# A change to a kernel

A Trainium2 kernel in raw Bass. Each change is traced through the code before it is run; then its result is given, and at the end why.

## The inputs

From the reference program:

~~~python
D_MODEL = 1024
BATCH = 1
SEQ = 256
DEPTH = 2
GRID_W = 64
CTX_LEN = 256
N_HEADS = D_MODEL // 128
HEAD_DIM = 64
V_DIM = 2 * HEAD_DIM
QK_WIDTH = N_HEADS * 2 * HEAD_DIM
V_WIDTH = N_HEADS * V_DIM
F_GROUPS = 4
F_WIDTH = D_MODEL // 2
F_GROUP_DIM = F_WIDTH // F_GROUPS
IN_WIDTH = 2 * QK_WIDTH + V_WIDTH + F_WIDTH
Q_BLOCK = 128
ROPE_THETA = 10000.0
ROPE_AXIS_DIM = HEAD_DIM // 2
ROPE_HALF = ROPE_AXIS_DIM // 2
ATTN_SCALE = HEAD_DIM ** -0.5
N_EXPERTS = 16
N_GROUPS = 4
EXPERTS_PER_GROUP = N_EXPERTS // N_GROUPS
TOP_K = 2
D_EXPERT = D_MODEL // 2
EPS = 1e-6
kernel_name = "hybrid_diffattn_fourier_groupmoe_dit"
_drawn_inputs = setup_inputs
def setup_inputs(seed: int = 0) -> dict:
    key = jax.random.key(seed)
    ks = jax.random.split(key, 24)
    f32 = jnp.float32
    L, D = DEPTH, D_MODEL
    nrm = lambda k, shape, s: jax.random.normal(k, shape, f32) * s
    return {
        "x": nrm(ks[0], (BATCH, SEQ, D), 1.0),
        "c": nrm(ks[1], (BATCH, D), 1.0),
        "ctx": nrm(ks[2], (BATCH, CTX_LEN, D), 1.0),
        "c_ctx": nrm(ks[3], (D,), 1.0),
        "w_ada": nrm(ks[4], (L, D, 6 * D), 0.5 * D ** -0.5),
        "b_ada": nrm(ks[5], (L, 6 * D), 0.02),
        "g_norm1": 1.0 + nrm(ks[6], (L, D), 0.02),
        "w_in": nrm(ks[7], (L, D, IN_WIDTH), D ** -0.5),
        "lam_qk": nrm(ks[8], (L, 4, HEAD_DIM), 0.1),
        "g_subln": 1.0 + nrm(ks[9], (L, V_DIM), 0.02),
        "w_attn_out": nrm(ks[10], (L, V_WIDTH, D), V_WIDTH ** -0.5),
        "w_four_out": nrm(ks[11], (L, F_WIDTH, D), F_WIDTH ** -0.5),
        "w_gate": nrm(ks[12], (L, D, 2 * D), D ** -0.5),
        "b_gate": nrm(ks[13], (L, 2 * D), 0.02),
        "w_out": nrm(ks[14], (L, D, D), D ** -0.5),
        "g_norm2": 1.0 + nrm(ks[15], (L, D), 0.02),
        "w_router": nrm(ks[16], (D, N_EXPERTS), D ** -0.5),
        "b_router": nrm(ks[17], (N_EXPERTS,), 0.01),
        "w_e_gate": nrm(ks[18], (L, N_EXPERTS, D, D_EXPERT), D ** -0.5),
        "w_e_up": nrm(ks[19], (L, N_EXPERTS, D, D_EXPERT), D ** -0.5),
        "w_e_down": nrm(ks[20], (L, N_EXPERTS, D_EXPERT, D), D_EXPERT ** -0.5),
        "g_final": 1.0 + nrm(ks[21], (D,), 0.02),
    }
def setup_inputs(seed=0):
    import zlib
    import numpy as np
    out = dict(_drawn_inputs(seed))
    spreads = {}
    factors = {'g_norm1': 4.028, 'lam_qk': 3.019, 'g_subln': 3.098, 'b_gate': 4.179, 'g_final': 2.75}
    for name, (base, spread) in spreads.items():
        noise = np.random.default_rng([zlib.crc32(name.encode()), seed]).standard_normal(out[name].shape)
        drawn = base * np.exp(spread * noise) if base else spread * noise
        out[name] = __import__('jax').numpy.asarray(drawn.astype(out[name].dtype))
    for name, factor in factors.items():
        out[name] = (out[name] * factor).astype(out[name].dtype)
    return out
~~~

## The kernel

This version passes the check below. Parts that the changes do not touch are left out, as marked.

~~~python
import math
from contextlib import ExitStack
import numpy as np
import concourse.bass as bass
from concourse import mybir
F32 = mybir.dt.float32
F32R = mybir.dt.float32r
I32 = mybir.dt.int32
U32 = mybir.dt.uint32
ACT = mybir.ActivationFunctionType
ALU = mybir.AluOpType
AX = mybir.AxisListType
P = 128
D = 1024
KT = D // P
T = 512
SEQ = 256
DEPTH = 2
HEADS = 8
HD = 64
# ... lines 21 to 26 left out
ATT_SCALE = HD ** -0.5
BIG = 3.0e38
CK = 2
CW = 512
# ... lines 31 to 38 stand in the diff
V_BADA, V_G1, V_G2, V_BG, V_SUB, V_GF, V_C = 0, 48, 56, 64, 80, 81, 89
V_ROWS = 105
C_ID, C_ONE, C_TRI = 0, 128, 256
C_RC, C_RS = 384, 640
# ... lines 43 to 46 left out
C_COLS = 2332
def constants():
# ... lines 49 to 55 left out
    axis, half, j = d // 32, (d % 32) // 16, d % 16
# ... lines 57 to 71 left out
    for k in range(4):
        t[:, C_TOK + 2 * k:C_TOK + 2 * k + 2] = (k * P + p)[:, None]
    return t.astype(np.float32)
def steps_of(layer):
# ... lines 76 to 93 stand in the diff
    es = ExitStack()
    base = -(-nc.sbuf_base // 64) * 64
    at = [base]
    def place(nbytes):
        o = at[0]
        at[0] += -(-nbytes // 32) * 32
        assert at[0] <= nc.sbuf_usable_end, (at[0], nc.sbuf_usable_end)
        return o
    def view(name, shape, dt, offset):
        return nc.alloc_sbuf_tensor_at(name, shape, dt, offset=offset)
    KB = 1024
    o_raw, o_hi, o_lo = place(RAW * 4 * KB), place(SPL * 4 * KB), place(SPL * 4 * KB)
    raw = view("w_raw", [P, RAW, CK, CW], F32, o_raw)
# ... lines 107 to 109 left out
    rX, rH, rQ, rV, rG = place(16 * KB), place(32 * KB), place(32 * KB), place(16 * KB), place(32 * KB)
    X = view("x_feat", [P, KT, T], F32, rX)
# ... lines 112 to 147 left out
    hT32 = view("he32", [P, KE, P], F32, rV + 10 * KB)
    G = view("g_four", [P, KT, T], F32, rG)
    GA = view("g_attn", [P, KT, T], F32, rG + 16 * KB)
    Y = view("dft_y", [P, 2, FG, 2, 2 * P], F32, rG + 16 * KB)
    rt = view("rope_t", [P, 2, SEQ], F32, rG + 16 * KB)
    tok0 = view("tok0", [P, 4, D], F32, rG)
    y1 = view("y1", [P, 4, D], F32, rG)
# ... lines 155 to 161 stand in the diff
        return view(name, shape, dt, place(int(np.prod(shape[1:])) * 4))
    vrow = view("vrow", [P, P], F32, rV)
    vrow1 = view("vrow1", [P, P], F32, rV + KB)
    vec = [small(f"vec{i}", [P, V_ROWS]) for i in range(DEPTH)]
    mod = [small(f"mod{i}", [P, 48, 2]) for i in range(DEPTH)]
# ... lines 167 to 174 stand in the diff
    warmed = small("warmed", [P, 1])
    lamv = view("lamv", [P, 4 * DEPTH, HD], F32, rV + 2 * KB)
    lprod = view("lprod", [P, 2 * DEPTH, HD], F32, rV + 4 * KB)
    lsum = small("lsum", [P, 2 * DEPTH])
    lexp = small("lexp", [P, 2 * DEPTH])
    nlam = small("nlam", [P, DEPTH])
    gsub = small("gsub", [P, 1])
# ... lines 182 to 226 left out
    ps = es.enter_context(nc.psum_tensor("ps", [P, 8, 512], F32))
# ... lines 228 to 232 left out
    def sem(name):
        return es.enter_context(nc.semaphore(name))
    def per_layer(*names):
        return [[sem(f"{name}_{i}") for i in range(DEPTH)] for name in names]
    raw_in = [sem(f"raw_in{i}") for i in range(RAW)]
    hi_ready, lo_ready, w_used = sem("hi_ready"), sem("lo_ready"), sem("w_used")
    cst_in, cst2_in, tok_in, small_in = sem("cst_in"), sem("cst2_in"), sem("tok_in"), sem("small_in")
    vec_in = [sem("vec0_in"), sem("vec1_in")]
    filled, pad_out = sem("filled"), sem("pad_out")
# ... lines 242 to 249 stand in the diff
    x_kept, x_back, roped, z_hi = per_layer("x_kept", "x_back", "roped", "z_hi")
    lam_in, lam_s, lam_e = sem("lam_in"), sem("lam_s"), sem("lam_e")
    a_s, a_neg, a_exp, a_comb, a_tr, a_trc, a_pv, a_oc = (
        sem(f"a_{k}") for k in ("s", "neg", "exp", "comb", "tr", "trc", "pv", "oc"))
# ... lines 254 to 256 left out
    picked, e_ids, fetching = sem("picked"), sem("e_ids"), sem("fetching")
    e_in = [sem("e_in_a"), sem("e_in_b")]
    e_xt, e_xh, e_xl, e_sig, e_gu, e_he, e_ht, e_hh, e_hl, e_ya, e_yd = (
        sem(f"e_{k}") for k in ("xt", "xh", "xl", "sig", "gu", "he", "ht", "hh", "hl", "ya", "yd"))
    f_go, f_in, f_dn, f_out, f_pe, f_act, f_dve = per_layer("f_go", "f_in", "f_dn", "f_out", "f_pe", "f_act", "f_dve")
    y_in = [sem(f"y_in{t}") for t in range(4)]
# ... lines 263 to 269 stand in the diff
    tiles = [[0, 1, 2, 3], [2, 3]]
    items = [[(h, q) for h in range(HEADS) for q in tiles[i]] for i in range(DEPTH)]
    first_item = [0, len(items[0])]
    keys = lambda q: SEQ if q < 2 else T
    def w_chunk(w, k0, n0):
# ... lines 275 to 290 stand in the diff
        exp0.append(n)
        n += NE * EXP_CHUNKS
# ... lines 293 to 300 stand in the diff
        owner.append(by)
    dft = [[(s, g) for s in range(i, 2) for g in range(FG)] for i in range(DEPTH)]
    for k in range(KT):
        add_tile(("x0", k), "act" if k % 2 else "dve")
    add_tile(("vec", 0), "dve")
    for i in range(DEPTH):
        add_tile((i, "n1"), "act")
        if i == 0:
            add_tile(("ada", 0), "dve")
            add_tile(("vec", 1), "dve")
        for s in steps_of(i):
            if i == 0 and s in ADA_TURN:
                add_tile(("ada", ADA_TURN[s]), "dve")
# ... lines 314 to 338 left out
                add_tile(("last", k), "act" if k % 2 else "dve")
    finish = {key: plan[(key[0], "WO", 1, 3)] + 0.5 if key[1:] == ("n2",) else t for key, t in plan.items()}
    done_at, signals = {}, 0
    for key in sorted(plan, key=finish.get):
        i = key[0]
        if key[1:] and key[1] in ("F", "GF", "WF", "QK", "V", "GA", "WA", "WO") and key[3] % 4 == 3:
            last = 3 if key[1] != "WF" else 1 + 2 * (key[3] // 4)
# ... lines 346 to 349 left out
    def bank(key):
        return ps[:, plan[key] % BANKS, :]
# ... lines 352 to 362 left out
        eng.wait_ge(*emptied(plan[key]))
    def wait_all_emptied(eng, key):
        for by, s_ in (("act", free_act), ("dve", free_dve)):
# ... lines 366 to 378 stand in the diff
        return 2 * SPL if in_experts(n) else SPL
    def whi(n):
        r = n % ring(n)
        return (whi4 if r < SPL else whi8)[:, r % SPL, :, :]
    def wlo(n):
# ... lines 384 to 396 stand in the diff
        return pe.matmul(acc, sl, mh, start=False, stop=last, skip_group_check=True)
    def turned(t, cap):
        return t[:, :, :].rearrange("p (b k) t -> p b k t", k=4)[:, :, :, 0:cap]
    def turned_ps(b0, nb, cap):
        return ps[:, b0:b0 + nb, 0:4 * cap].rearrange("p b (k t) -> p b k t", k=4)
    def spread(ap, shape):
        return ap.to_broadcast(shape)
    def load_vectors(eng, i):
        rows = [(V_C, c[0], 8), (V_C + 8, c_ctx, 8), (V_BADA, b_ada[i], 48), (V_G1, g_norm1[i], 8),
                (V_G2, g_norm2[i], 8), (V_BG, b_gate[i], 16), (V_SUB, g_subln[i], 1), (V_GF, g_final, 8)]
        for r, src, k in rows:
            eng.dma_start((vrow, vrow1)[i][r:r + k, :], src.rearrange("(k p) -> k p", p=P)).then_inc(vec_in[i], 16)
    block = es.enter_context(nc.Block())
    @block.sync
    def _(sp):
        sp.dma_start(cst[:, 0:C_TRI], consts[:, 0:C_TRI]).then_inc(cst_in, 16)
# ... lines 413 to 426 stand in the diff
                    k, cc = (ch % 2, ch // 2) if w is w_e_down else (ch, 0)
                    load(sp, n + ch, w_chunk(w[i, e], CK * k, CW * cc), it, 24)
            for e in range(2):
                weights(nb + 8 * e, w_e_gate, e)
                weights(nb + 8 * e + 4, w_e_up, e)
            with sp.Fori(0, NE // 2 - 1) as it:
# ... lines 433 to 438 left out
            sp.wait_ge(rt_loc[i], 1)
            over = sp.value_load(most[0:1, 0:1], min_val=0, max_val=T)
            nt = len(tiles[i])
            with sp.If(over > CAP[i]):
                sp.wait_ge(lo_ready, exp0[i] + NE * EXP_CHUNKS)
                with sp.Fori(0, NE) as e:
                    first = sp.value_load(starts[0:1, bass.ds(e, 1)], min_val=0, max_val=2 * T)
                    for r in range(nt):
                        k = e * nt + r
                        sp.wait_ge(f_go[i], k + 1)
                        sp.dma_start(xg[:, 0, :], hsort[bass.ds(first + r * P, P), :]).then_inc(f_in[i], 16)
# ... lines 450 to 452 left out
                        sp.wait_ge(f_pe[i], k * 4 + 2)
                        sp.dma_start(raw[:, 0:4, :, :].rearrange("p s k n -> p (s k n)").rearrange("p (k n) -> p k n", n=D),
                                     w_e_down[i, e].rearrange("(k p) n -> p k n", p=P)).then_inc(f_dn[i], 16)
                        sp.wait_ge(f_dve[i], k * 5 + 5)
                        sp.dma_start(ybuf[bass.ds(first + r * P, P), :], ytile[:, 0, :]).then_inc(f_out[i], 16)
                        sp.wait_ge(f_out[i], (k + 1) * 16)
                        sp.sem_inc(f_go[i], 1)
        for t in range(2):
            sp.wait_ge(out_ready, t + 1)
            sp.dma_start(out[0, t * P:(t + 1) * P, :], outt[:, t, :]).then_inc(out_done, 16)
# ... lines 463 to 469 stand in the diff
        pool.dma_start(lamv[:, :, :], lam_qk.rearrange("(a l) m d -> a (l m) d", a=1)
                       .to_broadcast([P, 4 * DEPTH, HD])).then_inc(lam_in, 16)
        pool.dma_start(wr[:, :, :], w_router.rearrange("(k p) n -> p k n", p=P)).then_inc(small_in, 16)
        pool.dma_start(brb[:, :], b_router.rearrange("(a n) -> a n", a=1).to_broadcast([P, NE])).then_inc(small_in, 16)
        pool.wait_ge(filled, 3)
# ... lines 475 to 477 left out
        for i in range(DEPTH):
            wait_all_emptied(pool, (i, "n1"))
            pool.wait_ge(roped[i], 1)
            pool.dma_start(xkeep, X[:, :, :].rearrange("p k t -> p (k t)")).then_inc(x_kept[i], 16)
            pool.wait_ge(x_kept[i], 16)
            pool.wait_ge(a_oc, first_item[i] + len(items[i]))
            pool.dma_start(X[:, :, :].rearrange("p k t -> p (k t)"), xkeep).then_inc(x_back[i], 16)
# ... lines 485 to 539 left out
    def _(pe):
        def turn_vectors(i, src):
            take_tile(pe, ("vec", i))
            pe.wait_ge(vec_in[i], 16 * 8)
            pe.transpose(bank(("vec", i))[:, 0:V_ROWS], src[0:V_ROWS, :], ident[0:V_ROWS, 0:V_ROWS]).then_inc(tile_done, 1)
        pe.wait_ge(cst_in, 16)
        pe.wait_ge(tok_in, 32)
        for k in range(KT):
            take_tile(pe, ("x0", k))
            for t in range(4):
# ... lines 550 to 570 stand in the diff
            if ks[0] == 0:
                take_tile(pe, key)
            for k in ks:
                pe.wait_ge(n_sq, o + k + 1)
                m = pe.matmul(bank(key)[:, c0:T], ones, sq[:, k % 2, c0:T], start=k == 0, stop=k == KT - 1)
                m.then_inc(n_squ if k < KT - 1 else tile_done, 1)
        def by_weights(n, ch, keys_, c0, moving, chunks):
            pe.wait_ge(lo_ready, n + 1)
            for k in range(CK):
                kt = CK * ch + k
# ... lines 581 to 588 left out
            m.then_inc(w_used, 1)
        def by_tokens(n, ch, keys_):
            pe.wait_ge(lo_ready, n + 1)
            for k in range(CK):
                kt = CK * ch + k
# ... lines 594 to 601 left out
            m.then_inc(w_used, 1)
        def dft_channels(i):
            for s, g in dft[i]:
# ... lines 605 to 607 left out
                for t in range(2):
                    c0 = s * SEQ + t * P
# ... lines 610 to 622 left out
        def attention(i):
            wait_all_emptied(pe, (i, "GA", 1, 3))
            pe.wait_ge(roped[i], 2 * HEADS)
            pe.wait_ge(ada_rows, 3)
            its, f = items[i], first_item[i]
            for j in range(len(its) + 3):
# ... lines 629 to 647 left out
                if t >= 0:
# ... lines 649 to 653 left out
                    for k in range(nk):
                        m = pe.matmul(ps[:, 6 + t % 2, 0:P], AT[:, t % 2, k * P:(k + 1) * P],
                                      V[:, k, h * P:(h + 1) * P], start=k == 0, stop=k == nk - 1, skip_group_check=True)
                    m.then_inc(a_pv, 1)
            for h in range(HEADS):
                pe.wait_ge(o_nrm[i], h + 1)
                take_tile(pe, (i, "OT", h))
                for q in tiles[i]:
# ... lines 662 to 673 stand in the diff
            c0 = col0[i]
            if i:
                norm_sum(f"n1_{i}", (i, "n1"), 0)
            else:
                pe.wait_ge(cst2_in, 16)
            for (s, ch), n in place_of[i].items():
                kind = s[0]
                if (s, ch) == (("GF", 0), 0):
                    dft_channels(i)
                if (s, ch) == (("GF", 1), 0):
# ... lines 684 to 697 stand in the diff
                elif kind == "V":
                    by_tokens(n, ch, [(i, "V", s[1], t) for t in range(4)])
                elif kind == "WA":
                    if (s[1], ch) == (0, 0):
                        attention(i)
                    if s[1] == 0:
                        pe.wait_ge(ot_l[i], CK * (ch + 1))
                    by_weights(n, ch, [(i, "WA", s[1], t) for t in range(4)], c0, (OThi, OTlo), 4)
                elif kind == "WO":
                    if s[1] == 0:
                        pe.wait_ge(m_l[i], CK * (ch + 1))
                    by_weights(n, ch, [(i, "WO", s[1], t) for t in range(4)], c0, (Hhi, Hlo), 4)
                else:
                    if kind == "F":
# ... lines 712 to 717 stand in the diff
            take_tile(pe, key)
            for k in range(KT):
                pe.wait_ge(n_hf, KT * (2 * i + 1) + k + 1)
                m = pe.matmul(bank(key)[0:NE, c0:T], wr[:, k, :], h2T[:, k, c0:T], start=k == 0, stop=k == KT - 1)
# ... lines 722 to 762 left out
            def into_hidden(n, e, m_, it=None):
# ... lines 764 to 768 left out
                for ch in range(4):
                    pe.wait_ge(lo_ready, scaled(n + ch + 1, it, 24))
                    for k in range(CK):
                        kt = CK * ch + k
# ... lines 773 to 780 left out
            def down(n, e, it=None):
# ... lines 782 to 784 left out
                for ch in range(4):
                    pe.wait_ge(lo_ready, scaled(n + ch + 1, it, 24))
                    for k in range(CK):
                        kt = CK * (ch % 2) + k
# ... lines 789 to 812 left out
            if i == DEPTH - 1:
                for k in range(KT):
                    key = ("last", k)
                    take_tile(pe, key)
                    for f in range(4 * (k % 2), 4 * (k % 2) + 4):
                        src = (X[:, f, SEQ:SEQ + P], X[:, f, SEQ + P:T], spread(mod[1][:, 40 + f, 0:1], [P, P]),
# ... lines 819 to 859 left out
    def _(act):
        act.wait_ge(filled, 3)
        norm_tile = {"n1_0": (0, "n1"), "n2_0": (0, "n2"), "n1_1": (1, "n1"), "n2_1": (1, "n2")}
        def warm(func):
            act.activation(warmed[:, :], epst[:, :], func)
        def norm_squares(name, c0, ready, ks=range(KT)):
            o = KT * norms[name]
            if ks[0] == 0:
                warm(ACT.Sqrt)
            for k in ks:
                wait_emptied(act, ready(k))
                if k >= 2:
                    act.wait_ge(n_squ, o - norms[name] + k - 1)
                act.activation(sq[:, k % 2, c0:T], X[:, k, c0:T], ACT.Square).then_inc(n_sq, 1)
        def norm_rms(name, c0):
# ... lines 875 to 881 stand in the diff
                if split and k >= 2:
                    act.wait_ge(n_lo, os + k - 1)
                dst = hf[:, k % 2] if split else h2T[:, k]
                for a_, b_, s in [p for p in streams if p[0] >= c0]:
                    kw = {"bias": bias(k, s)} if bias else {}
                    m = act.activation(dst[:, a_:b_], xn[:, k % 2, a_:b_], ACT.Identity, scale=scale(k, s), **kw)
                m.then_inc(n_hf, 1)
# ... lines 889 to 904 stand in the diff
                b = 4 * s[1] + t
                if kind == "WA":
                    act.wait_ge(m_f[i], b + 1)
                    act.activation(Hhi[:, b, c0:T], G[:, b, c0:T], ACT.Copy).then_inc(m_h[i], 1)
                    continue
                wait_tile(act, key)
                if kind == "F":
# ... lines 912 to 919 left out
                else:
# ... lines 921 to 923 left out
                    m = act.activation((GA if kind == "GA" else G)[:, b, c0:T], bank(key)[:, c0:T], ACT.Sigmoid,
                                       bias=vec[i][:, off:off + 1])
                m.then_inc(free_act, 1)
        def attention(i):
# ... lines 928 to 930 left out
            for j in range(len(its) + 4):
                if j == len(its):
                    warm(ACT.Sqrt)
                if j < len(its):
# ... lines 935 to 938 left out
                    for m_ in range(2):
                        act.activation(E[:, b, m_, 0:keys(q)], ps[:, 2 * b + m_, 0:keys(q)], ACT.Exp,
                                       bias=aneg[:, b, m_:m_ + 1], scale=ATT_SCALE,
                                       accum_out=asum[:, b, m_:m_ + 1]).then_inc(a_exp, 1)
                t = j - 2
                if 0 <= t < len(its):
# ... lines 945 to 948 left out
                    act.activation(AT[:, b, 0:keys(q)], ps[:, 4 + b, 0:keys(q)], ACT.Copy).then_inc(a_trc, 1)
# ... lines 950 to 959 left out
            act.activation(ostd[:, 0:no], oss[:, 0:no], ACT.Sqrt, bias=epst[:, 0:1], scale=1.0 / P).then_inc(o_std[i], 1)
            for h in range(HEADS):
# ... lines 962 to 965 left out
                act.activation(ot32[:, h % 2, col0[i]:T], bank(key)[:, col0[i]:T], ACT.Identity,
                               scale=gsub[:, 0:1]).then_inc(free_act, 1)
                wait_emptied(act, key)
                act.activation(OThi[:, h, col0[i]:T], ot32[:, h % 2, col0[i]:T], ACT.Copy).then_inc(ot_h[i], 1)
        def dft_channels(i):
            for s, g in dft[i]:
                key = (i, "Y", s, g)
                wait_tile(act, key)
                act.activation(Y[:, s, g, :, :].rearrange("p t n -> p (t n)"), bank(key), ACT.Copy).then_inc(free_act, 1)
        def dft_tokens(i):
            for s, g in dft[i]:
                key = (i, "Z", s, g)
                wait_tile(act, key)
                act.activation(Zhi[:, g, s * SEQ:(s + 1) * SEQ], bank(key)[:, 0:SEQ], ACT.Copy).then_inc(z_hi[i], 1)
        for k in range(1, KT, 2):
            wait_tile(act, ("x0", k))
# ... lines 982 to 996 stand in the diff
        act.wait_ge(cst2_in, 16)
# ... lines 998 to 1018 stand in the diff
                    dft_tokens(i)
                if n - SPL == place_of[i][(("WA", 0), 0)]:
                    attention(i)
                if n < exp0[i]:
                    split_hi(act, n)
                if n == place_of[i][(("WO", 1), 3)]:
                    norm_squares(f"n2_{i}", col0[i], lambda k: (i, "WO", 0, k), range(4))
            norm_squares(f"n2_{i}", col0[i], lambda k: (i, "WO", k // 4, k % 4), range(4, KT))
            norm_rms(f"n2_{i}", col0[i])
            act.wait_ge(mod_b, 1)
# ... lines 1029 to 1033 left out
            for t in tiles[i]:
                for half in range(2):
                    key = (i, "h2", t, half)
                    wait_tile(act, key)
                    act.activation(h2tok[:, t, half * CW:(half + 1) * CW], bank(key), ACT.Copy).then_inc(free_act, 1)
# ... lines 1039 to 1041 left out
            def tokens_hi(e):
                act.wait_ge(e_xt, cb + e + 1)
                act.activation(turned(xhi, cap), turned_ps(4, 2, cap), ACT.Copy).then_inc(e_xh, 1)
# ... lines 1045 to 1047 left out
            def sigmoid(n, it=None):
                act.wait_ge(w_used, scaled(n, it, 24))
                act.activation(sg[0:cap, :], ps[0:cap, 0, :], ACT.Sigmoid).then_inc(e_sig, 1)
            def hidden_hi(e):
                act.wait_ge(e_ht, cb + e + 1)
                act.activation(turned(hehi, cap), turned_ps(6, 1, cap), ACT.Copy).then_inc(e_hh, 1)
            def result(n, e, j, it=None):
                act.wait_ge(w_used, scaled(n, it, 24))
# ... lines 1056 to 1086 left out
            if i == DEPTH - 1:
                for k in range(1, KT, 2):
                    wait_tile(act, ("last", k))
                    act.activation(token_major[:, k // 2, CW:D], bank(("last", k)), ACT.Copy).then_inc(free_act, 1)
            over = act.value_load(most[0:1, 0:1], min_val=0, max_val=T)
            with act.If(over > CAP[i]):
                with act.Fori(0, NE * len(tiles[i])) as r:
                    act.wait_ge(f_pe[i], r * 4 + 2)
                    act.activation(sg[:, :], ps[:, 0, :], ACT.Sigmoid).then_inc(f_act[i], 1)
                    act.wait_ge(f_dve[i], r * 5 + 5)
        warm(ACT.Sqrt)
        for t in range(2):
            act.wait_ge(y_in[2 + t], 32 * DEPTH)
            act.activation(y1[:, 2 + t, :], y1[:, 2 + t, :], ACT.Identity, scale=gates[:, 0, 2 + t:3 + t]).then_inc(z_first, 1)
        for t in range(2):
# ... lines 1102 to 1104 left out
            act.activation(zss[:, 1, t:t + 1], zss[:, 0, t:t + 1], ACT.Sqrt, bias=epst[:, 0:1], scale=1.0 / D).then_inc(z_std, 1)
    @block.vector
    def _(dve):
        chain = [0]
        def link(ins):
            chain[0] += 1
            ins.then_inc(dve_chain, 1)
            dve.wait_ge(dve_chain, chain[0])
        def stt(o, a, s, b, op0, op1):
            return dve.scalar_tensor_tensor(out=o, in0=a, scalar=s, in1=b, op0=op0, op1=op1)
        def norm_inverse(name, c0):
# ... lines 1116 to 1122 stand in the diff
                    if k >= 2:
                        dve.wait_ge(n_hf, o + k - 1)
                    dve.tensor_tensor(xn[:, k % 2, c0:T], X[:, k, c0:T], rinv[:, c0:T], ALU.mult).then_inc(n_xn, 1)
                if split and k >= 1:
# ... lines 1127 to 1142 stand in the diff
            ins = dve.tensor_tensor(m, m, spread(bias, [P, b1 - b0, 2]), ALU.add)
            for sc, blk, g in ((sc1[i], 8, V_G1), (sc2[i], 32, V_G2)):
                if b0 <= blk < b1:
                    link(ins)
                    ins = stt(sc[:, :, :], mod[i][:, blk:blk + 8, :], 1.0,
                              spread(vec[i][:, g:g + 8].unsqueeze(2), [P, KT, 2]), ALU.add, ALU.mult)
            ins.then_inc(done, 1)
        def empty_step(i, s, half=1):
            c0, kind = col0[i], s[0]
            parts = [p for p in streams if p[0] >= c0]
            if kind == "QK":
                for t in range(4):
# ... lines 1155 to 1160 left out
                    dve.tensor_tensor(lat, lat, rt[:, t % 2, :], ALU.add).then_inc(roped[i], 1)
            elif kind == "WF":
                for t in range(4 * half, 4 * half + 4):
# ... lines 1164 to 1166 left out
                    dve.tensor_tensor(G[:, t, c0:T], bank(key)[:, c0:T], G[:, t, c0:T], ALU.mult).then_inc(free_dve, 1)
            elif kind == "WA":
                for t in range(4):
# ... lines 1170 to 1172 left out
                    dve.tensor_tensor(ga, bank(key)[:, c0:T], ga, ALU.mult).then_inc(free_dve, 1)
                    wait_emptied(dve, key)
                    dve.tensor_tensor(G[:, b, c0:T], G[:, b, c0:T], ga, ALU.add).then_inc(m_f[i], 1)
                for t in range(4):
                    b = 4 * s[1] + t
                    dve.wait_ge(m_h[i], b + 1)
                    dve.tensor_tensor(Hlo[:, b, c0:T], G[:, b, c0:T], Hhi[:, b, c0:T].bitcast(F32),
                                      ALU.subtract).then_inc(m_l[i], 1)
# ... lines 1181 to 1190 left out
        def attention(i):
# ... lines 1192 to 1215 left out
            tl, c0 = tiles[i], col0[i]
# ... lines 1217 to 1236 left out
        def route(i):
# ... lines 1238 to 1256 left out
            for m_, (a_, b_) in enumerate([(0, 1), (0, 2), (0, 3), (1, 2), (1, 3), (2, 3)]):
                ins = dve.tensor_tensor(v(pr)[:, :, :, m_], s4[:, :, :, a_], s4[:, :, :, b_], ALU.add)
# ... lines 1259 to 1317 left out
        def empty_vectors(i):
            wait_tile(dve, ("vec", i))
            dve.tensor_copy(vec[i][:, :], bank(("vec", i))[:, 0:V_ROWS]).then_inc(free_dve, 1)
        for k in range(0, KT, 2):
            wait_tile(dve, ("x0", k))
            dve.tensor_copy(X[:, k, :], bank(("x0", k))).then_inc(free_dve, 1)
# ... lines 1324 to 1356 stand in the diff
                if ch == 3:
                    empty_step(i, s)
                elif ch == 1 and s == ("WF", 0):
                    empty_step(i, s, 0)
                if n - 3 == place_of[i][(("GF", 1), 0)]:
                    dft_tokens(i)
                if n - SPL == place_of[i][(("WA", 0), 0)]:
# ... lines 1364 to 1370 stand in the diff
            norm(f"n2_{i}", col0[i], False)
            route(i)
            experts_tokens(i)
            nb, cb, cap = exp0[i], NE * i, CAP[i]
            def tokens_lo(e):
                dve.wait_ge(e_xh, cb + e + 1)
                dve.tensor_tensor(turned(xlo, cap), turned_ps(4, 2, cap), turned(xhi, cap).bitcast(F32), ALU.subtract).then_inc(e_xl, 1)
# ... lines 1378 to 1380 left out
            def gated(e, first=False):
# ... lines 1382 to 1384 left out
                dve.tensor_tensor(gu[0:cap, :], ps[0:cap, 0, :], sg[0:cap, :], ALU.mult).then_inc(e_gu, 1)
            def hidden(n, e, it=None):
                dve.wait_ge(w_used, scaled(n, it, 24))
                dve.wait_ge(e_gu, cb + e + 1)
                dve.tensor_tensor(he[0:cap, :], ps[0:cap, 1, :], gu[0:cap, :], ALU.mult).then_inc(e_he, 1)
            def hidden_lo(e):
                dve.wait_ge(e_hh, cb + e + 1)
                dve.tensor_tensor(turned(helo, cap), turned_ps(6, 1, cap), turned(hehi, cap).bitcast(F32), ALU.subtract).then_inc(e_hl, 1)
            def result(n, e, j, it=None):
                dve.wait_ge(w_used, scaled(n, it, 24))
                dve.wait_ge(y_free[i], e + 1)
                dve.tensor_copy(ytile[0:cap, j, CW:D], ps[0:cap, 3, :]).then_inc(e_yd, 1)
# ... lines 1397 to 1428 left out
                    wait_tile(dve, ("last", k))
                    dve.tensor_copy(token_major[:, k // 2, 0:CW], bank(("last", k))).then_inc(free_dve, 1)
# ... lines 1431 to 1473 left out
def kernel(**inputs):
# ... lines 1475 to 1478 left out
    for name in _INS:
        a = np.ascontiguousarray(inputs[name])
        arrays[f"in_{name}"] = a
        args.append(nc.dram_tensor(f"in_{name}", a.shape, mybir.dt.from_np(a.dtype), kind="ExternalInput").ap())
    arrays["in_consts"] = constants()
    args.append(nc.dram_tensor("in_consts", (P, C_COLS), F32, kind="ExternalInput").ap())
# ... lines 1485 to 1488 left out
~~~

## The check

Each version is built for the chip and then run in the instruction-level simulator with its race detector on. The run must end, and the outputs must be finite and agree with the reference within bounds. A version can fail by a data race, a semaphore race, a deadlock, NaN or inf, wrong values, a read of memory that it has not written, or a refusal by the build. The simulator fills memory that was never written with NaN and refuses most reads of bytes that still belong to an earlier tile.

## Change 1, to the kernel above

~~~diff
--- before.py
+++ after.py
@@ -31,8 +31,12 @@
 RAW = 8
 SPL = 4
 AG = 6 * D // CW
-AR = 4 * AG
-CPAD = 2 * AR - 4
+AC = 256
+AROWS = 32
+C0 = 30
+CPAD = 62
+AB = 4
+WS = 4
 BANKS = 7
 EXP_CHUNKS = 12
 CAP = (128, 80)
@@ -76,18 +80,12 @@
     return ([("F", 0), ("GF", 0), ("GF", 1), ("WF", 0)] + [("QK", g) for g in range(4)]
             + [("V", 0), ("V", 1), ("GA", 0), ("GA", 1), ("WA", 0), ("WA", 1), ("WO", 0), ("WO", 1)])
 def stream_of(layer):
-    ada = [(("ADA", 0, g), ch) for g in range(4, 12) for ch in range(4)]
-    ada += [(("ADA", 1, g), ch) for g in range(12) for ch in range(4)]
-    out = []
-    for n, s in enumerate(steps_of(layer)):
-        for ch in range(4):
-            out.append((s, ch))
-            if layer == 0:
-                take = 1 if n % 3 == 0 else 2
-                out += ada[:take]
-                ada = ada[take:]
-    assert layer or not ada
-    return out
+    return [(s, ch) for s in steps_of(layer) for ch in range(4)]
+ADA_GROUPS = [(0, g) for g in range(4)] + [(0, g) for g in range(4, AG)] + [(1, g) for g in range(AG)]
+ADA_PARTS = (4, AG, 2 * AG)
+ADA_AT = {}
+for _b in range(4, 2 * AG):
+    ADA_AT[((_b - 4) * 12 + 7) // 5] = _b
 def build(nc, x, c, ctx_tok, c_ctx, w_ada, b_ada, g_norm1, w_in, lam_qk, g_subln, w_attn_out,
           w_four_out, w_gate, b_gate, w_out, g_norm2, w_router, b_router, w_e_gate, w_e_up,
           w_e_down, g_final, consts, out):
@@ -155,7 +153,7 @@
     token_major = view("token_major", [P, 4, D], F32, rH)
     zsq = view("z_sq", [P, 2, D], F32, rH + 16 * KB)
     y2 = view("y2", [P, 4, D], F32, rG + 16 * KB)
-    ada_row = [view("ada_row_h", [P, CW], F32, rH + 30 * KB), view("ada_row_v", [P, CW], F32, rV + 8 * KB)]
+    ada_row = [view("ada_row_h", [P, AC], F32, rH + 30 * KB), view("ada_row_v", [P, AC], F32, rV + 8 * KB)]
     ada_row.append(ada_row[0])
     xT32 = view("xT32", [P, KT, P], F32, rG)
     def small(name, shape, dt=F32):
@@ -167,8 +165,7 @@
     sc1 = [small(f"sc1_{i}", [P, KT, 2]) for i in range(DEPTH)]
     sc2 = [small(f"sc2_{i}", [P, KT, 2]) for i in range(DEPTH)]
     csig = small("csig", [P, 16])
-    csil = small("csil", [P, 16])
-    cond = small("cond", [P, KT, CPAD], F32R)
+    cond = small("cond", [P, KT, CPAD])
     wr = small("wr", [P, KT, NE])
     brb = small("brb", [P, NE])
     epst = small("epst", [P, 1])
@@ -242,8 +239,8 @@
     tile_done = sem("tile_done")
     free_act, free_dve = sem("free_act"), sem("free_dve")
     dve_chain = sem("dve_chain")
-    cond_sig, cond_sil, cond_hi, cond_ready = sem("cond_sig"), sem("cond_sil"), sem("cond_hi"), sem("cond_ready")
-    ada_rows = sem("ada_rows")
+    cond_sig, cond_ready = sem("cond_sig"), sem("cond_ready")
+    ada_rows, ada_used = sem("ada_rows"), sem("ada_used")
     mod_a, mod_b = sem("mod_a"), sem("mod_b")
     n_sq, n_squ, n_xn, n_hf, n_hi, n_lo = (sem(f"n_{k}") for k in ("sq", "squ", "xn", "hf", "hi", "lo"))
     norms = {"n1_0": 0, "n2_0": 1, "n1_1": 2, "n2_1": 3}
@@ -263,7 +260,6 @@
     y_sum = [sem(f"y_sum_{i}") for i in range(DEPTH)]
     z_first, z_sum, z_ss, z_std, out_ready, out_done = (
         sem(k) for k in ("z_first", "z_sum", "z_ss", "z_std", "out_ready", "out_done"))
-    ahead = [1, 4]
     cs = lambda a, n: cst[:, a:a + n]
     ident, ones, tri = cs(C_ID, P), cs(C_ONE, P), cs(C_TRI, P)
     col0 = [0, SEQ]
@@ -275,16 +271,13 @@
         return w[k0 * P:(k0 + CK) * P, n0:n0 + CW].rearrange("(k p) n -> p k n", p=P)
     def chunk_of(i, s, ch):
         kind = s[0]
-        if kind == "ADA":
-            return w_chunk(w_ada[s[1]], CK * ch, CW * s[2])
         if kind == "WF":
             return w_chunk(w_four_out[i], CK * (ch % 2), CW * (ch // 2))
         w, n0 = {"F": (w_in[i], 3 * D), "GF": (w_gate[i], D), "QK": (w_in[i], 0), "V": (w_in[i], 2 * D),
                  "GA": (w_gate[i], 0), "WA": (w_attn_out[i], 0), "WO": (w_out[i], 0)}[kind]
         return w_chunk(w, CK * ch, n0 + CW * s[1])
-    ADA_A = 16
     mix0, exp0 = [], []
-    n = ADA_A
+    n = 0
     for i in range(DEPTH):
         mix0.append(n)
         n += len(stream_of(i))
@@ -293,8 +286,12 @@
     assert all(v % RAW == 0 for v in exp0)
     place_of = [{sc: mix0[i] + n for n, sc in enumerate(stream_of(i))} for i in range(DEPTH)]
     ADA_TURN = {("V", 0): 1, ("WA", 1): 2}
-    ada_last = [ADA_A - 1] + [place_of[0][(("ADA", i, AG - 1), 3)] for i in range(DEPTH)]
-    assert all(ada_last[p_] < place_of[0][(s, 0)] for s, p_ in ADA_TURN.items())
+    ada_part_of = lambda b: next(p_ for p_, e_ in enumerate(ADA_PARTS) if b < e_)
+    ada_ends = {e_ - 1: p_ for p_, e_ in enumerate(ADA_PARTS)}
+    turn_at = {place_of[0][(s, 0)]: p_ for s, p_ in ADA_TURN.items()}
+    for n, b in ADA_AT.items():
+        assert n < place_of[0][(("WA", 0), 0)]
+        assert b not in ada_ends or n < place_of[0][({v: k for k, v in ADA_TURN.items()}[ada_ends[b]], 0)]
     plan, owner = {}, []
     def add_tile(key, by):
         plan[key] = len(owner)
@@ -366,13 +363,27 @@
             eng.wait_ge(s_, sum(1 for o in owner[:plan[key] + 1] if o == by))
     def scaled(n, it, per):
         return n if it is None else n + it * per
+    def slot(n):
+        return n % WS if n < exp0[0] else n % RAW
     def raw_value(n, it, per):
-        v = 16 * (n // RAW + 1)
+        if n < exp0[0]:
+            return 16 * (n // WS + 1)
+        before = exp0[0] // WS if slot(n) < WS else 2 * AG * 4 // AB
+        v = 16 * (before + (n - exp0[0]) // RAW + 1)
         return v if it is None else v + it * (16 * (per // RAW))
     def load(sp, n, src, it=None, per=0):
-        if it is not None or n >= RAW:
-            sp.wait_ge(lo_ready, scaled(n - RAW + 1, it, per))
-        sp.dma_start(raw[:, n % RAW, :, :], src).then_inc(raw_in[n % RAW], 16)
+        if n >= exp0[0] and n < exp0[0] + RAW and slot(n) >= WS:
+            sp.wait_ge(ada_used, 2 * AG * 4)
+        elif it is not None or n >= WS:
+            sp.wait_ge(lo_ready, scaled(n - (WS if n < exp0[0] + WS else RAW) + 1, it, per))
+        sp.dma_start(raw[:, slot(n), :, :], src).then_inc(raw_in[slot(n)], 16)
+    def load_ada(sp, b):
+        layer, g = ADA_GROUPS[b]
+        for ch in range(4):
+            m = 4 * b + ch
+            if m >= AB:
+                sp.wait_ge(ada_used, m - AB + 1)
+            sp.dma_start(raw[:, WS + m % AB, :, :], w_chunk(w_ada[layer], CK * ch, CW * g)).then_inc(raw_in[WS + m % AB], 16)
     def in_experts(n):
         return any(exp0[i] <= n < exp0[i] + NE * EXP_CHUNKS for i in range(DEPTH))
     def ring(n):
@@ -384,13 +395,13 @@
         r = n % ring(n)
         return (wlo4 if r < SPL else wlo8)[:, r % SPL, :, :]
     def split_hi(act, n, it=None, per=0):
-        act.wait_ge(raw_in[n % RAW], raw_value(n, it, per))
+        act.wait_ge(raw_in[slot(n)], raw_value(n, it, per))
         if it is not None or n >= SPL:
             act.wait_ge(w_used, scaled(n - ring(n) + 1, it, per))
-        act.activation(whi(n), raw[:, n % RAW, :, :], ACT.Copy).then_inc(hi_ready, 1)
+        act.activation(whi(n), raw[:, slot(n), :, :], ACT.Copy).then_inc(hi_ready, 1)
     def split_lo(dve, n, it=None, per=0):
         dve.wait_ge(hi_ready, scaled(n + 1, it, per))
-        dve.tensor_tensor(wlo(n), raw[:, n % RAW, :, :], whi(n).bitcast(F32), ALU.subtract).then_inc(lo_ready, 1)
+        dve.tensor_tensor(wlo(n), raw[:, slot(n), :, :], whi(n).bitcast(F32), ALU.subtract).then_inc(lo_ready, 1)
     def product(pe, acc, sh, sl, mh, ml, first, last):
         pe.matmul(acc, sh, mh, start=first, stop=False, skip_group_check=True)
         pe.matmul(acc, sh, ml, start=False, stop=False, skip_group_check=True)
@@ -413,14 +424,23 @@
         for s_, src in enumerate((ctx_tok, x)):
             sp.dma_start(tok0[:, 2 * s_:2 * s_ + 2, :], src[0].rearrange("(t p) n -> p t n", p=P)).then_inc(tok_in, 16)
         load_vectors(sp, 0)
-        for n in range(ADA_A):
-            load(sp, n, w_chunk(w_ada[0], CK * (n % 4), CW * (n // 4)))
+        first4 = stream_of(0)[:WS]
+        for n, (s, ch) in enumerate(first4):
+            load(sp, n, chunk_of(0, s, ch))
+        for b in range(4):
+            load_ada(sp, b)
         sp.dma_start(cst[:, C_TRI:], consts[:, C_TRI:]).then_inc(cst2_in, 16)
+        load_ada(sp, 4)
+        ada_loads = {n + WS - 1: b + 1 for n, b in ADA_AT.items() if b + 1 < 2 * AG}
         for i in range(DEPTH):
             if i:
                 sp.wait_ge(y_in[3], 32 * i)
             for n, (s, ch) in enumerate(stream_of(i)):
+                if i == 0 and n < WS:
+                    continue
                 load(sp, mix0[i] + n, chunk_of(i, s, ch))
+                if i == 0 and n in ada_loads:
+                    load_ada(sp, ada_loads[n])
             nb = exp0[i]
             def weights(n, w, e, it=None):
                 for ch in range(4):
@@ -463,7 +483,7 @@
         sp.wait_ge(out_done, 32)
     @block.gpsimd
     def _(pool):
-        pool.memset(cond[:, :, :].bitcast(F32), 0.0).then_inc(filled, 1)
+        pool.memset(cond[:, :, :], 0.0).then_inc(filled, 1)
         pool.memset(epst[:, :], EPS).then_inc(filled, 1)
         pool.memset(zrow[:, :], 0.0).then_inc(filled, 1)
         load_vectors(pool, 1)
@@ -550,21 +570,27 @@
                 m = pe.transpose(bank(("x0", k))[:, t * P:(t + 1) * P], tok0[:, t, k * P:(k + 1) * P], ident)
             m.then_inc(tile_done, 1)
         turn_vectors(0, vrow)
-        def ada_chunk(n, g, ch, first, last):
-            pe.wait_ge(lo_ready, n + 1)
+        def ada_chunk(b, ch):
+            layer, g = ADA_GROUPS[b]
+            part = ada_part_of(b)
+            m_ = 4 * b + ch
+            first = ch == 0 and b == (0, *ADA_PARTS)[part]
+            last = ch == 3 and b in ada_ends
+            if first and part:
+                pe.wait_ge(ada_rows, part)
+            pe.wait_ge(raw_in[WS + m_ % AB], 16 * (m_ // AB + 1))
             for k in range(CK):
-                kt = CK * ch + k
-                at_g = cond[:, kt, AR - 4 - 4 * g:2 * AR - 4 - 4 * g]
-                pe.matmul(ps[0:AR, 7, :], at_g, whi(n)[:, k, :], start=first and k == 0, stop=False, skip_group_check=True)
-                m = pe.matmul(ps[0:AR, 7, :], at_g, wlo(n)[:, k, :], start=False, stop=last and k == CK - 1,
-                              skip_group_check=True)
-            m.then_inc(w_used, 1)
+                at_g = cond[:, CK * ch + k, C0 - 2 * g:C0 - 2 * g + AROWS]
+                for half in range(2):
+                    r0 = AROWS * (2 * k + half)
+                    m = pe.matmul(ps[r0:r0 + AROWS, 7, 0:AC], at_g, raw[:, WS + m_ % AB, k, half * AC:(half + 1) * AC],
+                                  start=first, stop=last, skip_group_check=True)
+            m.then_inc(ada_used, 1)
         def ada_turn(part):
             take_tile(pe, ("ada", part))
             pe.wait_ge(ada_rows, part + 1)
-            for ct in range(4):
-                m = pe.transpose(bank(("ada", part))[:, ct * AR:(ct + 1) * AR], ada_row[part][0:AR, ct * P:(ct + 1) * P],
-                                 ident[0:AR, 0:AR])
+            for ct in range(2):
+                m = pe.transpose(bank(("ada", part))[:, ct * P:(ct + 1) * P], ada_row[part][:, ct * P:(ct + 1) * P], ident)
             m.then_inc(tile_done, 1)
         def norm_sum(name, key, c0, ks=range(KT)):
             o = KT * norms[name]
@@ -662,12 +688,11 @@
                     m = pe.transpose(bank((i, "OT", h))[:, q * P:(q + 1) * P], O[:, q, h, :], ident)
                 m.then_inc(tile_done, 1)
         pe.wait_ge(filled, 3)
-        for n in range(ADA_A):
+        pe.wait_ge(cond_ready, 1)
+        for n in range(16):
             if n < KT:
                 norm_sum("n1_0", (0, "n1"), 0, [n])
-            if n == 0:
-                pe.wait_ge(cond_ready, 1)
-            ada_chunk(n, n // 4, n % 4, n == 0, n == ADA_A - 1)
+            ada_chunk(n // 4, n % 4)
         ada_turn(0)
         turn_vectors(1, vrow1)
         for i in range(DEPTH):
@@ -684,14 +709,9 @@
                     dft_tokens(i)
                 if (s, ch) == (("WO", 1), 3):
                     norm_sum(f"n2_{i}", (i, "n2"), c0, range(4))
-                if i == 0 and s in ADA_TURN and ch == 0:
-                    ada_turn(ADA_TURN[s])
-                if kind == "ADA":
-                    first = (s, ch) in ((("ADA", 0, ADA_A // 4), 0), (("ADA", 1, 0), 0))
-                    if first:
-                        pe.wait_ge(ada_rows, 1 + s[1])
-                    ada_chunk(n, s[2], ch, first, n in ada_last)
-                elif kind == "WF":
+                if i == 0 and n in turn_at:
+                    ada_turn(turn_at[n])
+                if kind == "WF":
                     if ch == 0:
                         wait_emptied(pe, (i, "Z") + dft[i][-1])
                     by_weights(n, ch % 2, [(i, "WF", 0, 4 * (ch // 2) + t) for t in range(4)], c0, (Zhi, Zlo), 2)
@@ -712,6 +732,9 @@
                         pe.wait_ge(n_lo, KT * i + CK * (ch + 1))
                     by_weights(n, ch, [(i, kind, s[1], t) for t in range(4)], 0 if kind == "QK" and s[1] >= 2 else c0,
                                (Hhi, Hlo), 4)
+                if i == 0 and n in ADA_AT:
+                    for ch_ in range(4):
+                        ada_chunk(ADA_AT[n], ch_)
             norm_sum(f"n2_{i}", (i, "n2"), c0, range(4, KT))
             pe.wait_ge(small_in, 32)
             key = (i, "log")
@@ -875,7 +898,7 @@
             key = norm_tile[name]
             wait_tile(act, key)
             act.activation(std[:, c0:T], bank(key)[:, c0:T], ACT.Sqrt, bias=epst[:, 0:1], scale=1.0 / D).then_inc(free_act, 1)
-        def norm_apply(name, c0, scale, bias, split, between={}):
+        def norm_apply(name, c0, scale, bias, split):
             o, os = KT * norms[name], KT * (norms[name] // 2)
             for k in range(KT):
                 act.wait_ge(n_xn, o + k + 1)
@@ -889,16 +912,12 @@
                 if split:
                     act.wait_ge(n_hf, o + k + 1)
                     act.activation(Hhi[:, k, :], hf[:, k % 2, :], ACT.Copy).then_inc(n_hi, 1)
-                if k in between:
-                    split_hi(act, between[k])
         def empty_ada(part):
-            act.wait_ge(w_used, ada_last[part] + 1)
-            act.activation(ada_row[part][0:AR, :], ps[0:AR, 7, :], ACT.Copy).then_inc(ada_rows, 1)
+            act.wait_ge(ada_used, 4 * ADA_PARTS[part])
+            act.activation(ada_row[part][:, :], ps[:, 7, 0:AC], ACT.Copy).then_inc(ada_rows, 1)
         def empty_step(i, s):
             c0, kind = col0[i], s[0]
-            if kind == "ADA" and s[2] == AG - 1:
-                empty_ada(1 + s[1])
-            if kind in ("ADA", "WF", "WO"):
+            if kind in ("WF", "WO"):
                 return
             for t in range(4):
                 key = (i, kind, s[1], t)
@@ -982,15 +1001,10 @@
             act.activation(X[:, k, :], bank(("x0", k)), ACT.Copy).then_inc(free_act, 1)
         wait_emptied(act, ("vec", 0))
         act.activation(csig[:, :], vec[0][:, V_C:V_C + 16], ACT.Sigmoid).then_inc(cond_sig, 1)
-        act.wait_ge(cond_sil, 1)
-        act.activation(cond[:, :, AR - 4:AR].rearrange("p k (s u) -> p s k u", u=2)[:, :, :, 0],
-                       csil[:, :].rearrange("p (s k) -> p s k", s=2), ACT.Copy).then_inc(cond_hi, 1)
-        for n in range(ADA_A):
-            if n < KT:
-                norm_squares("n1_0", 0, lambda k: ("x0", k), [n])
-            if n == KT:
-                norm_rms("n1_0", 0)
-            split_hi(act, n)
+        norm_squares("n1_0", 0, lambda k: ("x0", k))
+        norm_rms("n1_0", 0)
+        for ch in range(4):
+            split_hi(act, ch)
         act.wait_ge(lam_s, 1)
         act.activation(lexp[:, :], lsum[:, :], ACT.Exp).then_inc(lam_e, 1)
         empty_ada(0)
@@ -998,21 +1012,22 @@
         act.activation(tokr[:, :, :].rearrange("p t u -> p (t u)"), cs(C_TOK, 8), ACT.Copy)
         for i in range(DEPTH):
             n0 = mix0[i]
-            for ch in range(ahead[i]):
-                split_hi(act, n0 + ch)
             if i == 0:
                 act.wait_ge(mod_a, 1)
             else:
+                for ch in range(4):
+                    split_hi(act, n0 + ch)
                 norm_squares("n1_1", 0, lambda k: (0, "yT", k))
                 norm_rms("n1_1", 0)
                 act.wait_ge(mod_b, 2)
-            norm_apply(f"n1_{i}", 0, lambda k, s: sc1[i][:, k, s:s + 1], lambda k, s: mod[i][:, k, s:s + 1], True,
-                       {2 * ch - 1: n0 + ch for ch in range(ahead[i], 4)})
+            norm_apply(f"n1_{i}", 0, lambda k, s: sc1[i][:, k, s:s + 1], lambda k, s: mod[i][:, k, s:s + 1], True)
             at_chunk = {n: sc for sc, n in place_of[i].items()}
             for n in range(n0 + 4, exp0[i] + SPL):
                 s, ch = at_chunk.get(n - SPL, (None, 0))
                 if ch == 3:
                     empty_step(i, s)
+                if i == 0 and ADA_AT.get(n - SPL) in ada_ends:
+                    empty_ada(ada_ends[ADA_AT[n - SPL]])
                 if n - 3 == place_of[i][(("GF", 0), 0)]:
                     dft_channels(i)
                 if n - 3 == place_of[i][(("GF", 1), 0)]:
@@ -1116,7 +1131,7 @@
             key = {"n1_0": (0, "n1"), "n2_0": (0, "n2"), "n1_1": (1, "n1"), "n2_1": (1, "n2")}[name]
             wait_emptied(dve, key)
             link(dve.reciprocal(rinv[:, c0:T], std[:, c0:T]))
-        def norm(name, c0, split, between={}):
+        def norm(name, c0, split):
             o, os = KT * norms[name], KT * (norms[name] // 2)
             for k in range(KT + 1):
                 if k < KT:
@@ -1127,16 +1142,16 @@
                     dve.wait_ge(n_hi, os + k)
                     dve.tensor_tensor(Hlo[:, k - 1, :], hf[:, (k - 1) % 2, :], Hhi[:, k - 1, :].bitcast(F32),
                                       ALU.subtract).then_inc(n_lo, 1)
-                if k - 1 in between:
-                    split_lo(dve, between[k - 1])
         def adaln(part, i, g0, g1, done):
             b0, b1 = 4 * g0, 4 * g1
             m = mod[i][:, b0:b1, :]
             key = ("ada", part)
             wait_tile(dve, key)
-            for ct in range(4):
-                sums = bank(key)[:, ct * AR + 4 * g0:ct * AR + 4 * g1].rearrange("p (g s u) -> p g s u", s=2, u=2)
-                ins = dve.tensor_reduce(m.rearrange("p (g c) s -> p g c s", c=4)[:, :, ct, :], sums, AX.X, ALU.add)
+            for ct in range(2):
+                for half in range(2):
+                    sums = bank(key)[:, ct * P:(ct + 1) * P].rearrange("p (k h g s) -> p h g s k", k=2, h=2, s=2)
+                    ins = dve.tensor_reduce(m.rearrange("p (g c) s -> p g c s", c=4)[:, :, 2 * half + ct, :],
+                                            sums[:, half, g0:g1, :, :], AX.X, ALU.add)
             ins.then_inc(free_dve, 1)
             wait_emptied(dve, key)
             bias = vec[i][:, V_BADA + b0:V_BADA + b1].unsqueeze(2)
@@ -1324,33 +1339,30 @@
         empty_vectors(0)
         wait_emptied(dve, ("vec", 0))
         dve.wait_ge(cond_sig, 1)
-        dve.tensor_tensor(csil[:, :], csig[:, :], vec[0][:, V_C:V_C + 16], ALU.mult).then_inc(cond_sil, 1)
-        dve.wait_ge(cond_hi, 1)
-        cond4 = cond[:, :, AR - 4:AR].rearrange("p k (s u) -> p s k u", u=2)
-        dve.tensor_tensor(cond4[:, :, :, 1], csil[:, :].rearrange("p (s k) -> p s k", s=2),
-                          cond4[:, :, :, 0].bitcast(F32), ALU.subtract).then_inc(cond_ready, 1)
-        for n in range(ADA_A):
-            split_lo(dve, n)
-            if n == ADA_A // 2:
-                dve.wait_ge(lam_in, 16)
-                pairs = lamv[:, :, :].rearrange("p (a b) d -> p a b d", b=2)
-                link(dve.tensor_tensor(lprod[:, :, :], pairs[:, :, 0, :], pairs[:, :, 1, :], ALU.mult))
-                dve.tensor_reduce(lsum[:, :], lprod[:, :, :], AX.X, ALU.add).then_inc(lam_s, 1)
-                norm_inverse("n1_0", 0)
+        dve.wait_ge(filled, 3)
+        dve.tensor_tensor(cond[:, :, C0:C0 + 2].rearrange("p k s -> p s k"), csig[:, :].rearrange("p (s k) -> p s k", s=2),
+                          vec[0][:, V_C:V_C + 16].rearrange("p (s k) -> p s k", s=2), ALU.mult).then_inc(cond_ready, 1)
+        norm_inverse("n1_0", 0)
+        for ch in range(4):
+            split_lo(dve, ch)
+        dve.wait_ge(lam_in, 16)
+        pairs = lamv[:, :, :].rearrange("p (a b) d -> p a b d", b=2)
+        link(dve.tensor_tensor(lprod[:, :, :], pairs[:, :, 0, :], pairs[:, :, 1, :], ALU.mult))
+        dve.tensor_reduce(lsum[:, :], lprod[:, :, :], AX.X, ALU.add).then_inc(lam_s, 1)
         dve.wait_ge(lam_e, 1)
         link(dve.tensor_tensor(nlam[:, :], lexp[:, 1::2], lexp[:, 0::2], ALU.subtract))
         for i in range(DEPTH):
             link(dve.tensor_scalar(nlam[:, i:i + 1], nlam[:, i:i + 1], -lam_init[i], None, ALU.add))
-        adaln(0, 0, 0, ADA_A // 4, mod_a)
+        adaln(0, 0, 0, 4, mod_a)
         for i in range(DEPTH):
             n0 = mix0[i]
-            for ch in range(ahead[i]):
-                split_lo(dve, n0 + ch)
             if i:
+                for ch in range(4):
+                    split_lo(dve, n0 + ch)
                 norm_inverse(f"n1_{i}", 0)
+            norm(f"n1_{i}", 0, True)
             if i == 0:
                 empty_vectors(1)
-            norm(f"n1_{i}", 0, True, {2 * ch - 1: n0 + ch for ch in range(ahead[i], 4)})
             at_chunk = {n: sc for sc, n in place_of[i].items()}
             for n in range(n0 + 4, exp0[i] + SPL):
                 s, ch = at_chunk.get(n - SPL, (None, 0))
@@ -1364,7 +1376,7 @@
                     attention(i)
                 for s_, part in ADA_TURN.items():
                     if i == 0 and n - SPL == place_of[0][(s_, 0)]:
-                        adaln(part, part - 1, 0 if part == 2 else ADA_A // 4, AG, mod_b)
+                        adaln(part, part - 1, 0 if part == 2 else 4, AG, mod_b)
                 if n < exp0[i]:
                     split_lo(dve, n)
             norm_inverse(f"n2_{i}", col0[i])
~~~

### Trace

Step 1. Hunks in order.
- Constants: AC=256, AROWS=32, C0=30, CPAD=62, AB=4, WS=4.
- `stream_of` drops ADA chunks; `ADA_AT` places groups 4..23.
- `ada_row` becomes [P, 256]. `cond` becomes F32 [P,8,62]. `csil`, `cond_sil`, `cond_hi` and `ahead` go; `ada_used` arrives.
- Stream numbering starts at 0, with new ends and asserts.
- `slot`, `raw_value`, `load`, `load_ada`: raw slots 0-3 serve layer-0 weights, 4-7 serve ada.
- `split_hi`, `split_lo` use `slot(n)`.
- SP issue order; gpsimd memset without bitcast.
- PE `ada_chunk` in bank 7, and `ada_turn`; PE prologue and loop.
- ACT `norm_apply`, `empty_ada`, prologue and loop.
- DVE `norm`, `adaln`, prologue and loop.

Step 2. Numbering. Layer 0 has 16 steps of 4, so F is 0-3, GF 4-11, WF 12-15, QK 16-31, V 32-39, GA 40-47, WA 48-55, WO 56-63. Thus exp0[0]=64, mix0[1]=64+192=256, exp0[1]=320, and both exp0 values divide by 8. `((_b - 4) * 12 + 7) // 5` gives b=4→1, 5→3, 6→6, 11→18, 12→20, 22→44, 23→47, all distinct. The asserts ask 47<48, 18<32 (V,0) and 47<52 (WA,1). They hold. `turn_at` is {32:1, 52:2}.

Step 3. Do raw slots and counts agree? For n<64 the slot is n%4 and the value 16*(n//4+1), so slots 0-3 end at 16 loads. Ada loads are 24*4=96, so slots 4-7 end at 24 loads. For n=64 `before` is 16 and the wait is 16*17; for n=68, slot 4, `before` is 96//4=24 and the wait is 16*25; for n=256, slot 0, it is 16*(16+24+1). Each matches the true load count.

Overwrites: n=4 waits lo_ready 1; n=64 waits 61, the split of n=60 in slot 0; n=68..71 wait ada_used 96; n=72 waits lo_ready 65. Ada m waits ada_used m-3. One load per slot is in flight, so no wait is fed by two loads. The Fori offsets are left out; the iteration step 16*(24//8)=48 is unchanged.

Step 4. Is the padded stationary operand right? For group g the slice is cond[:, kt, 30-2g : 62-2g]. At g=0 it is 30..61, inside CPAD=62; at g=11 it is 8..39. The two live columns 30, 31 land on rows 2g and 2g+1, up to 22, 23. Other rows receive zeros, which come from the memset. DVE now writes the live columns itself and has `dve.wait_ge(filled, 3)` first, so that write follows the memset. PE waits `cond_ready`. The product takes `csig` as "p (s k)" and `vec` as "p (s k)", both [P,2,8], against the output "p s k". `cond_sig` orders the ACT write. All closed.

Step 5. PSUM accumulation. r0 = 32*(2k+half) is 0, 32, 64, 96. `start=first` is true for ch 0 of b=0, 4, 12, so each quadrant gets exactly one start per part. The Trainium skill's PSUM page says first_mm clears the bank over the written quadrants only, so four groups in one bank stay independent. Operands start at SBUF partition 0 with different column tiles; the same page allows different column tiles into one bank and restricts row tiles only. The TensorE page lists column starts 0/32/64/96. K=128, M=32, N=256, both operands F32, no narrow dtype mix.

Could PE restart bank 7 while ACT reads? `if first and part: pe.wait_ge(ada_rows, part)` closes b=4 and b=12; attention, which uses banks 6 and 7, waits ada_rows 3. ACT waits ada_used 16, 48 or 96 before reading all 128 rows and 256 columns, every one of which was written.

Step 6. Layout after transposition. Bank column ct*128+32*(2k+half)+2g+s is read as "(k h g s)" with k=2, h=2, s=2, so g spans 16: 128=2*2*16*2. Reducing over k adds the two contraction halves; chunks are already accumulated. Weight column half*256+ct*128+p belongs to block c=2*half+ct, exactly the destination index. The inputs are [P,g,2,2] and the output [P,g,2]. Part 1 takes g 4..11, part 2 takes 0..11. The bank span 256 fits, and only one PSUM input is used.

Step 7. Is there a circular wait at start? PE needs cond_ready, which needs vec 0 and csig; ACT issues csig before `norm_squares`. ACT's square k waits n_squ k-1; PE alternates norm_sum k with ada chunk k, and ada loads wait only ada_used. `norm_rms` follows norm_sum 7, then split_hi 0-3. DVE `norm_inverse` waits that, then split_lo 0-3, lam_s. ACT waits lam_s, then does empty_ada(0), PE turns, DVE runs adaln, mod_a. No edge returns. `empty_vectors(1)` after norm delays only tile 11, whose bank is first reused by tile 18; F tiles are 12-15.

Step 8. Steady state. ada_loads is {n+3: b+1}: after load(4) SP waits for b=4, consumed after PE chunk 1; after load(6), b=5 after chunk 3; after load(47), b=22 after chunk 44. SP therefore stalls with weights loaded three chunks beyond what PE must finish.

Does ACT need a later load first? At PE chunk 4 `dft_channels` wants ACT at n=7, requiring split 6, and load 6 is issued before its stall, which needs only PE chunk 3. PE chunk 8 wants ACT at n=11, requiring load 10, behind the stall on b=6 after chunk 6, already past. b=12 at chunk 20 waits ada_rows 2; ACT gives it at n=22, `empty_ada` preceding split_hi(22), needing loads to 21, which SP issues before load_ada(12). b=23 after chunk 47 feeds ACT at n=51, before ACT attention at n=52. The chain moves.

Step 9. Reused memory. ada_row[0] at rH+30 KB covers Hlo's last block; the norm writes it only after mod_a. ada_row[2] is written after ada_used 96, which follows PE's chunk 47, the last GA read of Hlo; PE matmuls complete in program order by the TensorE page. DVE rewrites Hlo block 7 after WA,1 tiles, which PE issues after ada_turn(2) at n=52. ada_row[1] at rV+8 KB is read at n=32, before any V tile is emptied. Attention buffer aliases are left out and cannot be checked, but the row buffer shrinks in place.

Step 10. w_used and lo_ready no longer count ada chunks, and n no longer numbers them, so n+1 still matches. Experts' ring change at n=64: split_hi waits w_used 57, while whi4 slot 0 was last read by n=60; ACT has already passed `norm_rms("n2_0")`, whose tile follows every WO matmul on PE. At n=256, w_used 253 covers n=248. SBUF shrinks: cond 1984 bytes, csil gone.

Step 11. Weighing. No fault followed from the printed lines. The riskiest new access is PE reading raw slots 4-7 directly into four quadrants of bank 7; `raw_in[WS + m_ % AB]`, `ada_used` and the `ada_rows` wait on `first and part` close it. Remaining doubt lies in builder treatment of fp32 column tiles and in unseen aliases. The forecast is a pass.

Verdict before the run: it passes the check (chance of passing: 83 in 100).

### Result

The version passed the check. It also gave the right result on a Trainium2 chip.

## Why change 1 passed

A near version failed with a data race:

~~~text
RaceCondition: Single-core race (core 0)
READ(w_raw_49) without proper synchronization with prior op WRITE(w_raw_49) that updates raw_in0 to 32, but this READ only waited on raw_in0 >= 16. The prior op is SDMA packets on HWDGE queue of SP (qSPDynamicHW) engines 0,1,2,3,4,5,6,7,8,9,10,11,12,13,14,15 (#36 on engine 0).
Prior Instruction I-221 :  SP DMACopy wait:S[lo_ready]>=1 out=[dt.float32@w_raw_49_set:[[8192, 128], [512, 2], [1, 512]]] in=[dt.float32@in_w_gate_set+1024:[[2048, 128], [262144, 2], [1, 512]]] queue=qSPDynamicHW mode=Copy oob_is_err=True cce_op=AluOpType.bypass single_packet=False ant_dge_precooked=True  update:S[raw_in0]+=16
[cut]
~~~

From that version to this one:

~~~diff
--- before.py
+++ after.py
@@ -396,5 +396,5 @@
         return (wlo4 if r < SPL else wlo8)[:, r % SPL, :, :]
     def split_hi(act, n, it=None, per=0):
-        act.wait_ge(raw_in[n % RAW], raw_value(n, it, per))
+        act.wait_ge(raw_in[slot(n)], raw_value(n, it, per))
         if it is not None or n >= SPL:
             act.wait_ge(w_used, scaled(n - ring(n) + 1, it, per))
~~~

The change splits the raw ring. For n below 64, weights use slots 0-3; ada groups use slots 4-7. Four lines must name the same slot: the load, the wait in `split_hi`, and the raw operands of `split_hi` and `split_lo`. `load` increments `raw_in[slot(n)]`, and `split_hi` reads `raw[:, slot(n), :, :]` after `act.wait_ge(raw_in[slot(n)], raw_value(n, it, per))`. Thus n=4 waits raw_in0 >= 32, its own load.

The near version kept `raw_in[n % RAW]` there. For n=4 that is raw_in4 >= 32, which the ada load m=4 into slot 4 satisfies. The ACT's only raw_in0 wait was then 16, from n=0. The message prints exactly this: the write "updates raw_in0 to 32", the read "only waited on raw_in0 >= 16". The prior SP copy waits lo_ready >= 1 and reads in_w_gate at 1024, so it is the load of n=4. The message does not name the reader; likely it is the ACT copy in `split_hi`.

In the kernel before the change, `n % RAW` was right, because `load` used it for slot and semaphore alike. The deciding rule comes from the code and message: a read of a slot needs a wait from which its load's completion follows, in `split_lo` through `hi_ready`, and in `split_hi` on the semaphore that this slot's DMA increments. The DMA page gives the reason: data has landed only once that full increment arrives.

The trace in hindsight. The forecast was right. Step 3 decided it: its slots and values, 16*(n//4+1) below 64, 16*17 at n=64 and 16*25 at n=68, recount correctly. It checked the values without quoting the semaphore index in `split_hi`, the one place where the near version broke, and the last step ranked the ada reads as riskier.

Some statements rested on left-out lines, among them step 7's "F tiles are 12-15", since part of the tile plan is not printed, and step 9's placing of Hlo's last block at rH+30 KB. The result settles the doubt about fp32 column tiles, for both simulator and chip, and gave no failure from the unseen aliases.

To carry over. When a buffer ring is split into two sub-rings with new slot numbering, check at every access that the buffer index, the semaphore index waited on and the count all belong to the slot that the load filled.
